# A change to a kernel

A Trainium2 kernel in raw Bass. Each change is traced through the code before it is run; then its result is given, and at the end why.

## The inputs

From the reference program:

~~~python
D_MODEL = 2048
BATCH = 1
SEQ = 256
DEPTH = 1
HEAD_DIM = 128
N_HEADS = D_MODEL // HEAD_DIM
H_A = N_HEADS // 2
H_B = N_HEADS - H_A
D_A = H_A * HEAD_DIM
D_B = H_B * HEAD_DIM
D_PROJ = 3 * D_A + 3 * D_B + H_B
DILATED_PATTERNS = ((128, 1), (512, 4), (2048, 16))
NUM_BUCKETS = 32
MAX_DISTANCE = 2048
FOX_BLOCK = 128
D_FF = ((8 * D_MODEL // 3 + 127) // 128) * 128
RMS_EPS = 1e-6
NEG_INF = -1e30
ATTN_SCALE = HEAD_DIM ** -0.5
kernel_name = "hybrid_dilated_fox_macaron"
_drawn_inputs = setup_inputs
def setup_inputs(seed: int = 0) -> dict:
    key = jax.random.key(seed)
    ks = jax.random.split(key, 17)
    f32 = jnp.float32
    def gain(k, shape):
        return (1.0 + 0.02 * jax.random.normal(k, shape)).astype(f32)
    x = jax.random.normal(ks[0], (BATCH, SEQ, D_MODEL), f32)
    ffn1_norm = gain(ks[1], (DEPTH, D_MODEL))
    ffn1_w_in = jax.random.normal(ks[2], (DEPTH, D_MODEL, 2 * D_FF), f32) * D_MODEL ** -0.5
    ffn1_w_out = jax.random.normal(ks[3], (DEPTH, D_FF, D_MODEL), f32) * D_FF ** -0.5
    mix_norm = gain(ks[4], (DEPTH, D_MODEL))
    w_in = jax.random.normal(ks[5], (DEPTH, D_MODEL, D_PROJ), f32) * D_MODEL ** -0.5
    q_norm_a = gain(ks[6], (DEPTH, HEAD_DIM))
    k_norm_a = gain(ks[7], (DEPTH, HEAD_DIM))
    q_norm_b = gain(ks[8], (DEPTH, HEAD_DIM))
    k_norm_b = gain(ks[9], (DEPTH, HEAD_DIM))
    forget_bias = (jnp.linspace(1.0, 4.0, H_B, dtype=f32)[None, :]
                   + 0.1 * jax.random.normal(ks[10], (DEPTH, H_B), f32))
    rel_bias_table = 0.5 * jax.random.normal(ks[11], (NUM_BUCKETS, H_A), f32)
    w_out = jax.random.normal(ks[12], (DEPTH, D_A + D_B, D_MODEL), f32) * (D_A + D_B) ** -0.5
    ffn2_norm = gain(ks[13], (DEPTH, D_MODEL))
    ffn2_w_in = jax.random.normal(ks[14], (DEPTH, D_MODEL, 2 * D_FF), f32) * D_MODEL ** -0.5
    ffn2_w_out = jax.random.normal(ks[15], (DEPTH, D_FF, D_MODEL), f32) * D_FF ** -0.5
    return {"x": x, "ffn1_norm": ffn1_norm, "ffn1_w_in": ffn1_w_in, "ffn1_w_out": ffn1_w_out,
            "mix_norm": mix_norm, "w_in": w_in, "q_norm_a": q_norm_a, "k_norm_a": k_norm_a,
            "q_norm_b": q_norm_b, "k_norm_b": k_norm_b, "forget_bias": forget_bias,
            "rel_bias_table": rel_bias_table, "w_out": w_out, "ffn2_norm": ffn2_norm,
            "ffn2_w_in": ffn2_w_in, "ffn2_w_out": ffn2_w_out}
def setup_inputs(seed=0):
    import zlib
    import numpy as np
    out = dict(_drawn_inputs(seed))
    spreads = {}
    factors = {'ffn1_norm': 6.069,
     'mix_norm': 6.224,
     'q_norm_a': 8.0,
     'k_norm_a': 8.0,
     'q_norm_b': 8.0,
     'k_norm_b': 8.0,
     'ffn2_norm': 7.337}
    for name, (base, spread) in spreads.items():
        noise = np.random.default_rng([zlib.crc32(name.encode()), seed]).standard_normal(out[name].shape)
        drawn = base * np.exp(spread * noise) if base else spread * noise
        out[name] = __import__('jax').numpy.asarray(drawn.astype(out[name].dtype))
    for name, factor in factors.items():
        out[name] = (out[name] * factor).astype(out[name].dtype)
    return out
~~~

## The kernel

This version passes the check below. Parts that the changes do not touch are left out, as marked.

~~~python
import math
from contextlib import ExitStack
import numpy as np
import concourse.bass as bass
from concourse import mybir
P = 128
D_MODEL, SEQ, HEAD_DIM = 2048, 256, 128
D_FF = ((8 * D_MODEL // 3 + 127) // 128) * 128
KT = D_MODEL // P
FT = D_FF // P
TB = SEQ // P
H_A = H_B = 8
# ... lines 13 to 18 left out
PATTERNS = ((128, 1), (512, 4), (2048, 16))
VEC = 384
W = 512
UNITS = -(-D_FF // W)
UNIT_W = [min(W, D_FF - W * j) for j in range(UNITS)]
IN_HALVES = KT // 2
N_OUT = D_MODEL // W
PASSES = 2
GROUPS = N_HEADS // 4
N_QKV = 3 * GROUPS
RAW_SLOTS, QKV_RAW_SLOTS, SLOTS, ACT_SLOTS = 6, 3, 4, 4
ACT_PAIRS = -(-FT // 2)
T1, B11, G0, T2, B21, T3, G1, B22, T4, U0 = 0, 2, 4, 6, 8, 10, 12, 14, 16, 18
UNIT_HALVES = 22
LOAD = {"B11": 0, "B12": 1, "B22": 2, "G0": 3, "B21": 4, "G1": 5, "U0": 6, "U1": 7}
IN, OUT = [0, 0], [0, 0]
IN_LEN = 2 * IN_HALVES + UNIT_HALVES * (UNITS - 1)
OUT[0] = IN[0] + IN_LEN
QKV = OUT[0] + PASSES * FT
WO = QKV + N_QKV * IN_HALVES
IN[1] = WO + N_OUT * IN_HALVES
OUT[1] = IN[1] + IN_LEN
END = OUT[1] + PASSES * FT
IN_P, OUT_P = [0, 0], [0, 0]
OUT_P[0] = 8 * UNITS
QKV_P = OUT_P[0] + PASSES * ACT_PAIRS
WO_P = QKV_P + N_QKV * 4
IN_P[1] = WO_P + N_OUT * 4
OUT_P[1] = IN_P[1] + 8 * UNITS
END_P = OUT_P[1] + PASSES * ACT_PAIRS
def unit_half(u, j):
    return IN[u] + (2 * IN_HALVES + UNIT_HALVES * (j - 1) if j else 0)
def raw_slot(n):
    for first, slots in ((OUT_P[1], RAW_SLOTS), (IN_P[1], RAW_SLOTS), (QKV_P, QKV_RAW_SLOTS), (OUT_P[0], RAW_SLOTS), (0, RAW_SLOTS)):
        if n >= first:
            return (n - first) % slots
RAW_FULL = {}
for _n in range(END_P):
    RAW_FULL[_n] = 16 * (1 + sum(1 for _m in range(_n) if raw_slot(_m) == raw_slot(_n)))
WO_ORDER = ([(0, i) for i in range(6)] + [(1, i) for i in range(6)] + [(0, 6), (0, 7), (1, 6), (1, 7)]
            + [(n, i) for n in (2, 3) for i in range(IN_HALVES)])
WO_DONE = [13, 15, 23, 31]
def logit_slot(head):
    return IN_HALVES * (3 * (head // 4) + 2) + 6 + 2 * (head % 4)
def layer(nc, io, out):
    f32, f32r = mybir.dt.float32, mybir.dt.float32r
    ALU, ACT, AX = mybir.AluOpType, mybir.ActivationFunctionType, mybir.AxisListType
    ctx = ExitStack()
    with ctx:
# ... lines 68 to 73 left out
        x = sb("x", [P, TB, D_MODEL])
# ... lines 75 to 77 left out
        whi = sb("whi", [P, SLOTS, 2 * W], f32r)
        wlo = sb("wlo", [P, SLOTS, 2 * W], f32r)
        raw_at = place[0]
        raw = sb("raw", [P, RAW_SLOTS, 4 * W])
        tsum_at = place[0]
        tsum = sb("tsum", [P, 4 * W])
        gset = sb("gset", [P, 2, TB, W])
        p1s = sb("p1s", [P, W])
# ... lines 86 to 88 left out
        ident = sb("ident", [P, P])
# ... lines 90 to 111 left out
        aw_hi = sb("aw_hi", [P, ACT_SLOTS, 2, SEQ], f32r)
        aw_lo = sb("aw_lo", [P, ACT_SLOTS, 2, SEQ], f32r)
# ... lines 114 to 123 left out
        mult = sb("mult", [P, 3 * P])
# ... lines 125 to 139 left out
        bank = [ctx.enter_context(nc.psum_tensor(f"bank{i}", [P, W], f32)) for i in range(8)]
        acc = [bank[4:6], bank[6:8]]
        turn_bank, logit_bank, probT_bank, o_bank = bank[0:4]
        out_banks = [bank[4:6], bank[6:8], bank[0:2], bank[2:4]]
# ... lines 144 to 155 left out
        def sem(name):
            return ctx.enter_context(nc.semaphore(name))
        raw_full = [sem(f"raw_full{s}") for s in range(RAW_SLOTS)]
        def piece_half(n, i, n_el):
            return raw[:, raw_slot(n), i * n_el:(i + 1) * n_el]
# ... lines 161 to 163 left out
        def act_slot(u, c, p):
            return ((PASSES * u + c) * ACT_PAIRS + p) % ACT_SLOTS
        weights_hi, weights_lo, weights_used = sem("weights_hi"), sem("weights_lo"), sem("weights_used")
        x_loaded = [sem(f"x_loaded{c}") for c in range(N_OUT)]
        gains_loaded, gains2_loaded, f_loaded, vec_loaded, mixer_loaded, vec_stored, vec_copied = (
            sem(n) for n in ("gains_loaded", "gains2_loaded", "f_loaded", "vec_loaded", "mixer_loaded", "vec_stored", "vec_copied"))
        small_set, ident_zero, ident_ready, table_warm = (sem(n) for n in ("small_set", "ident_zero", "ident_ready", "table_warm"))
        gains_psum, gains_ready, gqk_ready, vec_psum, vec_ready, wf_hi_ready, wf_ready, fT_ready = (
            sem(n) for n in ("gains_psum", "gains_ready", "gqk_ready", "vec_psum", "vec_ready", "wf_hi_ready", "wf_ready", "fT_ready"))
        x_updated, x_psum, x_hi, x_ready = (sem(n) for n in ("x_updated", "x_psum", "x_hi", "x_ready"))
        ss_done, xss_ready, xms_ready, rstd_ready = (sem(n) for n in ("ss_done", "xss_ready", "xms_ready", "rstd_ready"))
        silu_done, act_f_done, act_psum, act_copied, aw_hi_ready, aw_ready = (
            sem(n) for n in ("silu_done", "act_f_done", "act_psum", "act_copied", "aw_hi_ready", "aw_ready"))
        xg_ready, s_summed, s_hi, s_ready = (sem(n) for n in ("xg_ready", "s_summed", "s_hi", "s_ready"))
        sums_done, copied, w_done, gate_added, c11_done = (
            sem(n) for n in ("sums_done", "copied", "w_done", "gate_added", "c11_done"))
        sq_done, hss_ready, hms_ready, hr_ready, hsc_ready, qn_ready, qk_psum, qkT_ready, v_ready = (
            sem(n) for n in ("sq_done", "hss_ready", "hms_ready", "hr_ready", "hsc_ready", "qn_ready", "qk_psum", "qkT_ready", "v_ready"))
        f_psum, f_copied, f_added, f_z_ready, f_m_ready, f_exped, f_logged, nlf_ready = (
            sem(n) for n in ("f_psum", "f_copied", "f_added", "f_z_ready", "f_m_ready", "f_exped", "f_logged", "nlf_ready"))
        ncum_psum, ncum_ready, row_psum, d_built = (sem(n) for n in ("ncum_psum", "ncum_ready", "row_psum", "d_built"))
        logit_psum, logit_ready, max_ready, nmax_ready, exp_ready, den_ready, rden_ready, prob_ready = (
# ... lines 186 to 192 stand in the diff
            def free(n):
                for u in range(2):
                    if IN_P[u] <= n < OUT_P[u]:
                        j, i = (n - IN_P[u]) // 8, (n - IN_P[u]) % 8
                        if j == 0:
                            return weights_lo, IN[u] + 2 * i + 2
                        if i == LOAD["B11"]:
                            return sums_done, 4 * ((UNITS - 1) * u + j)
                        last = {LOAD["B21"]: B21, LOAD["B12"]: T3, LOAD["B22"]: B22, LOAD["G0"]: G0, LOAD["G1"]: G1, LOAD["U0"]: U0, LOAD["U1"]: U0 + 2}[i]
                        return weights_lo, unit_half(u, j) + last + 2
                    end = (QKV_P, END_P)[u]
                    if OUT_P[u] <= n < end:
                        c, q = (n - OUT_P[u]) // ACT_PAIRS, (n - OUT_P[u]) % ACT_PAIRS
                        return weights_lo, OUT[u] + FT * c + min(2 * q + 2, FT)
                return weights_lo, QKV + 2 * (n - QKV_P) + 2
            def piece(n, src, tiles, w):
                slot = raw_slot(n)
                before = [m for m in range(n) if raw_slot(m) == slot]
                if before:
                    sem_free, value = free(before[-1])
                    sp.wait_ge(sem_free, value)
                sp.dma_start(raw[:, slot, 0:tiles * w].rearrange("p (k f) -> p k f", k=tiles), src).then_inc(raw_full[slot], 16)
            x_rows = io["x"][0].rearrange("(b p) d -> p b d", p=P)
            for u in range(2):
                w_in = io[f"ffn{u + 1}_w_in"][0].rearrange("(k p) f -> p k f", p=P)
                w_out = io[f"ffn{u + 1}_w_out"][0].rearrange("(t p) d -> p t d", p=P)
                for j in range(UNITS):
                    n, w = IN_P[u] + 8 * j, UNIT_W[j]
                    gate, up = slice(W * j, W * j + w), slice(D_FF + W * j, D_FF + W * j + w)
                    if j == 0:
                        for q in range(4):
                            if u == 0:
# ... lines 225 to 231 stand in the diff
                        piece(n + LOAD["B11"], w_in[:, 8:12, up], 4, w)
                        piece(n + LOAD["B12"], w_in[:, 8:12, gate], 4, w)
                        piece(n + LOAD["B22"], w_in[:, 12:16, gate], 4, w)
                        piece(n + LOAD["G0"], w_in[:, 0:4, gate], 4, w)
                        piece(n + LOAD["B21"], w_in[:, 12:16, up], 4, w)
                        piece(n + LOAD["G1"], w_in[:, 4:8, gate], 4, w)
                        piece(n + LOAD["U0"], w_in[:, 0:4, up], 4, w)
                        piece(n + LOAD["U1"], w_in[:, 4:8, up], 4, w)
                n = OUT_P[u]
                for c in range(PASSES):
                    for t in range(0, FT, 2):
                        tiles = min(2, FT - t)
                        piece(n, w_out[:, t:t + tiles, 2 * W * c:2 * W * (c + 1)], tiles, 2 * W)
                        n += 1
                if u == 0:
                    w_mix = io["w_in"][0].rearrange("(k p) f -> p k f", p=P)
                    for g in range(GROUPS):
                        for r in range(3):
                            col = (g // 2) * 3 * D_A + r * D_A + (g % 2) * W
                            for q in range(4):
                                piece(n, w_mix[:, 4 * q:4 * q + 4, col:col + W], 4, W)
                                n += 1
                    w_o = io["w_out"][0].rearrange("(k p) d -> p k d", p=P)
                    for c, i in WO_ORDER[0::2]:
                        piece(n, w_o[:, 2 * i:2 * i + 4, W * c:W * c + W], 4, W)
# ... lines 257 to 263 stand in the diff
        def _(pool):
            pool.memset(neg_half[:], -0.5).then_inc(small_set, 1)
            pool.memset(warm[:], 0.0).then_inc(small_set, 1)
            pool.memset(ident[:], 0.0).then_inc(ident_zero, 1)
            pool.wait_ge(ident_zero, 1)
            pool.affine_select(out=ident[:], in_=ident[:], compare_op=ALU.not_equal, fill=1.0, base=0,
                               pattern=[[-1, P]], channel_multiplier=1).then_inc(ident_ready, 1)
# ... lines 271 to 277 left out
            def x_power(s):
                pool.wait_ge(xms_ready, s + 1)
                pool.tensor_tensor(rstd[:, s, :], xms[:, s, :], neg_half[:, 0:TB], ALU.pow).then_inc(rstd_ready, 1)
# ... lines 281 to 286 left out
            pool.wait_ge(weights_lo, OUT[0])
            pool.dma_start(wf[:], io["w_in"][0].rearrange("(k p) f -> p k f", p=P)[:, :, 6 * D_A:6 * D_A + H_B]).then_inc(f_loaded, 16)
            pool.dma_start(f_bias[:], io["forget_bias"].to_broadcast([P, H_B])).then_inc(f_loaded, 16)
            pool.dma_start(mult[:], io["c_mult"]).then_inc(mixer_loaded, 16)
            pool.dma_start(causal[:], io["c_causal"]).then_inc(mixer_loaded, 16)
            pool.dma_start(upper[:], io["c_upper"]).then_inc(mixer_loaded, 16)
            pool.wait_ge(weights_lo, QKV)
            pool.wait_ge(vec_copied, 16)
            for b in range(TB):
# ... lines 296 to 299 left out
            for m in range(2 * GROUPS):
                pool.wait_ge(hms_ready, m + 1)
                pool.tensor_tensor(hr[:], hms[:], neg_half[:].rearrange("p (b i) -> p b i", b=TB), ALU.pow).then_inc(hr_ready, 1)
            x_power(2)
        @block.tensor
        def _(pe):
            mm = nc.tensor.matmul
            def half(h, banks, ks, w, stationary, k_total):
                pe.wait_ge(weights_lo, h + 1)
                slot = h % SLOTS
                for i, k in enumerate(ks):
                    hi, lo = whi[:, slot, i * w:(i + 1) * w], wlo[:, slot, i * w:(i + 1) * w]
                    for b in range(TB):
                        tok = slice(b * P, (b + 1) * P)
                        mm(banks[b][:, 0:w], stationary[:, k, 0, tok], hi, start=k == 0, stop=False, skip_group_check=True)
                        mm(banks[b][:, 0:w], stationary[:, k, 0, tok], lo, start=False, stop=False, skip_group_check=True)
# ... lines 316 to 321 stand in the diff
                else:
                    pe.wait_ge(x_loaded[n], 16)
                before = 16 * s + 4 * (n if s else n - 1)
                if before > 0:
                    pe.wait_ge(x_ready, before)
                banks = x_turn_banks(s, n)
                for i in range(4):
                    for b in range(TB):
                        last = nc.tensor.transpose(banks[i // 2][:, (i % 2) * SEQ + b * P:(i % 2) * SEQ + (b + 1) * P],
                                                   x[:, b, (4 * n + i) * P:(4 * n + i + 1) * P], ident[:])
                last.then_inc(x_psum, 1)
            def act_turn(u, j):
                pe.wait_ge(act_f_done, 2 * (UNITS * u + j + 1))
                if UNITS * u + j:
                    pe.wait_ge(act_copied, ACT_PAIRS * u + 2 * j)
                banks = act_turn_banks(j)
                for i in range(UNIT_W[j] // P):
                    for b in range(TB):
                        last = nc.tensor.transpose(banks[i // 2][:, (i % 2) * SEQ + b * P:(i % 2) * SEQ + (b + 1) * P],
                                                   gset[:, j % 2, b, i * P:(i + 1) * P], ident[:])
                last.then_inc(act_psum, 1)
            def small_products():
                pe.wait_ge(gains2_loaded, 6 * 16)
                rows = 2 * KT + 4
                nc.tensor.transpose(bank[6][:, 0:rows], gain_rows2[:], ident[0:rows, 0:rows]).then_inc(gains_psum, 1)
                pe.wait_ge(vec_loaded, 48)
                mm(bank[7][0:H_A, 0:VEC], table[:], one_hot[:], start=True, stop=True).then_inc(vec_psum, 1)
            def form(h, bank_out, stationary, w, start):
                for i in range(2):
                    pe.wait_ge(weights_lo, h + i + 1)
                    slot = (h + i) % SLOTS
                    for k in range(2):
                        hi, lo = whi[:, slot, k * w:(k + 1) * w], wlo[:, slot, k * w:(k + 1) * w]
                        st_hi, st_lo = stationary(2 * i + k, 0), stationary(2 * i + k, 1)
                        mm(bank_out[:, 0:w], st_hi, hi, start=start and i == 0 and k == 0, stop=False, skip_group_check=True)
                        mm(bank_out[:, 0:w], st_hi, lo, start=False, stop=False, skip_group_check=True)
                        last = mm(bank_out[:, 0:w], st_lo, hi, start=False, stop=i == 1 and k == 1, skip_group_check=True)
                    last.then_inc(weights_used, 1)
            def plain(h, k, banks, starts, w, last_k):
                pe.wait_ge(weights_lo, h + 1)
                slot = h % SLOTS
                for i in range(2):
                    hi, lo = whi[:, slot, i * w:(i + 1) * w], wlo[:, slot, i * w:(i + 1) * w]
                    for b in range(TB):
                        tok = slice(b * P, (b + 1) * P)
                        mm(banks[b][:, 0:w], xs[:, k + i, 0, tok], hi, start=starts[b] and k + i == 0, stop=False, skip_group_check=True)
                        mm(banks[b][:, 0:w], xs[:, k + i, 0, tok], lo, start=False, stop=False, skip_group_check=True)
                        last = mm(banks[b][:, 0:w], xs[:, k + i, 1, tok], hi, start=False, stop=k + i == last_k, skip_group_check=True)
                last.then_inc(weights_used, 1)
            def plain_unit(u):
                Y, V, Z, X = unit_banks(0)
# ... lines 373 to 384 left out
            def unit(u, j):
                Y, V, Z, X = unit_banks(j)
# ... lines 387 to 408 left out
                form(base + B22, Z, lambda k, t: sf[:, 3, k, t, :], w, False)
                pe.wait_ge(w_done, first + 1)
                form(base + T4, Y, lambda k, t: xs[:, 12 + k, t, blk1], w, False)
                for i in range(4):
                    plain(base + U0 + i, 2 * i, (V, Y), (False, False), w, 7)
            def ffn_out(u):
# ... lines 415 to 421 stand in the diff
                        pe.wait_ge(weights_lo, h + 1)
                        for b in range(TB):
                            tok = slice(b * P, (b + 1) * P)
                            st_hi, st_lo = aw_hi[:, a, k % 2, tok], aw_lo[:, a, k % 2, tok]
                            for i in range(2):
                                hi, lo = whi[:, slot, i * W:(i + 1) * W], wlo[:, slot, i * W:(i + 1) * W]
                                mm(banks[i][b][:], st_hi, hi, start=k == 0, stop=False, skip_group_check=True)
                                mm(banks[i][b][:], st_hi, lo, start=False, stop=False, skip_group_check=True)
                                last = mm(banks[i][b][:], st_lo, hi, start=False, stop=k == FT - 1, skip_group_check=True)
                        last.then_inc(weights_used, 1)
                        if c == 0 and k == 3:
# ... lines 433 to 438 stand in the diff
                    pe.wait_ge(qkT_ready, 2 * m + r)
                for i in range(2):
                    for b in range(TB):
                        last = nc.tensor.transpose(turn_bank[:, i * SEQ + b * P:i * SEQ + (b + 1) * P],
                                                   qn[:, b, (2 * r + i) * P:(2 * r + i + 1) * P], ident[:])
                last.then_inc(qk_psum, 1)
            def forget_product():
                pe.wait_ge(wf_ready, 1)
                pe.wait_ge(x_ready, 32)
                for k in range(KT):
                    mm(o_bank[0:2 * H_B, 0:SEQ], wfs[:, k].rearrange("p a h -> p (a h)"), xs[:, k, 0, :], start=k == 0, stop=False,
                       skip_group_check=True)
                    last = mm(o_bank[0:H_B, 0:SEQ], wfs[:, k, 0, :], xs[:, k, 1, :], start=False, stop=k == KT - 1,
                              skip_group_check=True)
                last.then_inc(f_psum, 1)
            def forget_turn():
                pe.wait_ge(fT_ready, 1)
                for b in range(TB):
                    last = nc.tensor.transpose(o_bank[:, b * 2 * H_B:(b + 1) * 2 * H_B], fT[:, b * P:(b + 1) * P],
                                               ident[0:2 * H_B, 0:2 * H_B])
                last.then_inc(f_psum, 1)
            def forget_sums():
                pe.wait_ge(nlf_ready, 1)
                pe.wait_ge(mixer_loaded, 5 * 16)
                mm(o_bank[:, 0:H_B], upper[:, 0, 0:P], nlf[:, 0, :], start=True, stop=True, skip_group_check=True)
                mm(o_bank[:, H_B:2 * H_B], upper[:, 0, P:SEQ], nlf[:, 0, :], start=True, stop=False, skip_group_check=True)
                mm(o_bank[:, H_B:2 * H_B], upper[:, 1, P:SEQ], nlf[:, 1, :], start=False, stop=True,
                   skip_group_check=True).then_inc(ncum_psum, 1)
            def forget_rows(pair):
                for h in (2 * pair, 2 * pair + 1):
                    bank = (logit_bank, probT_bank)[h % 2]
                    if h > 1:
                        pe.wait_ge(d_built, h - 1)
                    mm(bank[:, 0:SEQ], nlf[:, 0, h:h + 1].to_broadcast([P, P]), upper[:, 0, :], start=True, stop=False,
                       skip_group_check=True)
                    mm(bank[:, P:SEQ], nlf[:, 1, h:h + 1].to_broadcast([P, P]), upper[:, 1, P:SEQ], start=False, stop=True,
                       skip_group_check=True).then_inc(row_psum, 1)
            def logits(head):
# ... lines 477 to 483 left out
                mm(logit_bank[:, P:3 * P], qT[:, i, P:2 * P], kT[:, i, :], start=True, stop=True,
                   skip_group_check=True).then_inc(logit_psum, 1)
            def prob_turn(head):
# ... lines 487 to 489 left out
                for c in range(3):
                    last = nc.tensor.transpose(probT_bank[:, c * P:(c + 1) * P], pnorm[:, head % 2, c * P:(c + 1) * P], ident[:])
                last.then_inc(probT_psum, 1)
            def weighted(head):
# ... lines 494 to 500 left out
                mm(o_bank[:, P:SEQ], vN[:, 1, col:col + P], pT[:, SEQ:3 * P], start=False, stop=True,
                   skip_group_check=True).then_inc(o_psum, 1)
# ... lines 503 to 527 left out
            def qkv():
                for t in range(IN_HALVES * N_QKV):
# ... lines 530 to 532 left out
                    half(QKV + t, acc[c % 2], (2 * hh, 2 * hh + 1), W, xs, KT)
                    between(t)
            def out_projection():
                for p, (n, i) in enumerate(WO_ORDER):
                    if n > 1 and i == 0:
                        pe.wait_ge(x_updated, 8 + 2 * (n - 1))
                    pe.wait_ge(mix_ready, 2 * i + 2)
                    half(WO + p, acc[n % 2], (2 * i, 2 * i + 1), W, mix, N_HEADS)
                    between(QKV - QKV + IN_HALVES * N_QKV + p)
# ... lines 542 to 551 stand in the diff
            ffn_out(0)
            qkv()
            out_projection()
            plain_unit(1)
            for j in range(1, UNITS):
                unit(1, j)
            ffn_out(1)
        @block.scalar
        def _(act_e):
            A = nc.scalar.activation
            def loaded(n):
                act_e.wait_ge(raw_full[raw_slot(n)], RAW_FULL[n])
            def split(h, src, n_el):
                if h >= SLOTS:
                    act_e.wait_ge(weights_used, h - SLOTS + 1)
                A(whi[:, h % SLOTS, 0:n_el], src, ACT.Copy).then_inc(weights_hi, 1)
            def mixer_split(t):
# ... lines 569 to 578 stand in the diff
            def x_squares(s, n):
                if s:
                    act_e.wait_ge(x_updated, 8 * (s - 1) + 2 * (n + 1))
                else:
                    act_e.wait_ge(x_loaded[n], 16)
                for b in range(TB):
                    if s or n:
                        act_e.wait_ge(ss_done, 8 * s + 2 * n + b - 1)
                    A(junk[:, b, :], x[:, b, n * W:(n + 1) * W], ACT.Square, accum_out=ss4[:, s, b, n:n + 1]).then_inc(ss_done, 1)
            def silu(u, j):
                Y, V, Z, X = unit_banks(j)
                w, s = UNIT_W[j], j % 2
                act_e.wait_ge(rstd_ready, 2 * u + 1)
                if j == 0:
                    act_e.wait_ge(weights_used, IN[u] + IN_HALVES)
                else:
                    act_e.wait_ge(gate_added, 2 * ((UNITS - 1) * u + j))
                for b in range(TB):
                    src = (Z, X)[b][:, 0:w] if j == 0 else gset[:, s, b, 0:w]
                    A(gset[:, s, b, 0:w], src, ACT.Silu, scale=rstd[:, 2 * u, b:b + 1]).then_inc(silu_done, 1)
            def act_copy(u, j):
# ... lines 600 to 602 left out
                tiles, banks = UNIT_W[j] // P, act_turn_banks(j)
                for i in range(0, tiles, 2):
                    n = min(2, tiles - i)
                    A(act[:, 4 * j + i:4 * j + i + n, :], banks[i // 2][:, 0:n * SEQ].rearrange("p (k s) -> p k s", k=n),
                      ACT.Copy).then_inc(act_copied, 1)
            def act_window_hi(u, c, p):
                tiles = min(2, FT - 2 * p)
                act_e.wait_ge(act_copied, ACT_PAIRS * u + p + 1)
                if p >= ACT_SLOTS:
                    act_e.wait_ge(weights_used, OUT[u] + FT * c + 2 * (p - ACT_SLOTS) + 2)
                elif c:
                    act_e.wait_ge(weights_used, OUT[u] + min(2 * (ACT_PAIRS - ACT_SLOTS + p) + 2, FT))
                else:
# ... lines 616 to 622 stand in the diff
                else:
                    act_e.dma_start(out[0, b * P:(b + 1) * P, n * W:(n + 1) * W], x[:, b, n * W:(n + 1) * W]).then_inc(stored, 16)
            def plain_unit(u):
# ... lines 626 to 647 stand in the diff
                first, w2 = (UNITS - 1) * u + j - 1, 2 * w
                act_e.wait_ge(sums_done, 4 * first + 1)
                for i in range(2):
                    split(base + T1 + i, tsum[:, i * w2:(i + 1) * w2], w2)
                loaded(n + LOAD["B11"])
                for i in range(2):
                    split(base + B11 + i, piece_half(n + LOAD["B11"], i, w2), w2)
                loaded(n + LOAD["G0"])
# ... lines 656 to 665 left out
                loaded(n + LOAD["B21"])
# ... lines 667 to 734 left out
            def exps(head):
                act_e.wait_ge(nmax_ready, head + 1)
                q = head % 2
                for b in range(TB):
                    c = slice(b * P, b * P + (b + 1) * P)
                    last = A(prob[:, q, c], prob[:, q, c], ACT.Exp, bias=nmx[:, q, b:b + 1],
# ... lines 741 to 800 left out
            for p in range(len(WO_ORDER)):
                mixer_split(IN_HALVES * N_QKV + p)
                mixer(IN_HALVES * N_QKV + p)
                for c in range(3):
                    if p == WO_DONE[c] + 7:
                        x_split_hi(2, c)
                    if p == WO_DONE[c] + 8:
                        x_squares(2, c)
# ... lines 809 to 813 left out
            store(3, 1)
        @block.vector
        def _(dve):
            V = nc.vector
            def split(h, src, n_el):
                dve.wait_ge(weights_hi, h + 1)
                V.tensor_tensor(wlo[:, h % SLOTS, 0:n_el], src, whi[:, h % SLOTS, 0:n_el].bitcast(f32),
# ... lines 821 to 829 stand in the diff
                                           gains[:, 16 * s + k:16 * s + k + 1], xs[:, k, 0, :].bitcast(f32),
                                           ALU.mult, ALU.subtract).then_inc(x_ready, 1)
            def form_inputs(u):
                dve.wait_ge(x_ready, 16 * (2 * u + 1))
                V.tensor_tensor(xg[:], xs[:, KT // 2:KT, 0, :].bitcast(f32), xs[:, KT // 2:KT, 1, :].bitcast(f32),
                                ALU.add).then_inc(xg_ready, 1)
            def form_sums(u):
                dve.wait_ge(xg_ready, u + 1)
                A11, A21, A12, A22 = xg[:, 0:4, 0:P], xg[:, 0:4, P:2 * P], xg[:, 4:8, 0:P], xg[:, 4:8, P:2 * P]
                V.tensor_tensor(A22, A21, A22, ALU.add).then_inc(s_summed, 1)
# ... lines 840 to 848 left out
            def x_stats(s):
                dve.wait_ge(ss_done, 8 * (s + 1))
                V.reduce_sum(xss[:, s, :], ss4[:, s, :, :], AX.X).then_inc(xss_ready, 1)
                dve.wait_ge(xss_ready, s + 1)
                V.tensor_scalar(xms[:, s, :], xss[:, s, :], 1.0 / D_MODEL, EPS, ALU.mult, ALU.add).then_inc(xms_ready, 1)
            def x_update(done, banks, n, factor):
                dve.wait_ge(weights_used, done)
                for b in range(TB):
                    V.scalar_tensor_tensor(x[:, b, n * W:(n + 1) * W], banks[b][:], factor, x[:, b, n * W:(n + 1) * W],
                                           ALU.mult, ALU.add).then_inc(x_updated, 1)
            def swiglu(u, j):
                Y, V_, Z, X = unit_banks(j)
                U, w, s = UNITS * u + j, UNIT_W[j], j % 2
                dve.wait_ge(weights_used, unit_half(u, j + 1) if j + 1 < UNITS else OUT[u])
                dve.wait_ge(rstd_ready, 2 * u + 1)
                dve.wait_ge(silu_done, 2 * U + 2)
                V.scalar_tensor_tensor(gset[:, s, 1, 0:w], Y[:, 0:w], rstd[:, 2 * u, 1:2], gset[:, s, 1, 0:w],
                                       ALU.mult, ALU.mult).then_inc(act_f_done, 1)
                if j:
                    V.tensor_tensor(p1s[:, 0:w], V_[:, 0:w], p1s[:, 0:w], ALU.add).then_inc(c11_done, 1)
                    dve.wait_ge(c11_done, (UNITS - 1) * u + j)
                up0 = p1s if j else V_
                V.scalar_tensor_tensor(gset[:, s, 0, 0:w], up0[:, 0:w], rstd[:, 2 * u, 0:1], gset[:, s, 0, 0:w],
                                       ALU.mult, ALU.mult).then_inc(act_f_done, 1)
            def act_window_lo(u, c, p):
                tiles, a = min(2, FT - 2 * p), act_slot(u, c, p)
                dve.wait_ge(aw_hi_ready, ACT_PAIRS * (PASSES * u + c) + p + 1)
                V.tensor_tensor(aw_lo[:, a, 0:tiles, :], act[:, 2 * p:2 * p + tiles, :], aw_hi[:, a, 0:tiles, :].bitcast(f32),
                                ALU.subtract).then_inc(aw_ready, 1)
            def small_values():
                dve.wait_ge(gains_psum, 2)
                V.tensor_copy(gains[:, KT:3 * KT + 4], bank[6][:, 0:2 * KT + 4]).then_inc(gains_ready, 1)
                dve.wait_ge(gains_ready, 2)
                for g in range(2):
                    q = 3 * KT + 2 * g
                    V.scalar_tensor_tensor(gqk[:, g:g + 1], gains[:, q:q + 1], SCALE, gains[:, q + 1:q + 2],
                                           ALU.mult, ALU.mult).then_inc(gqk_ready, 1)
                dve.wait_ge(vec_psum, 1)
                V.tensor_tensor(vec[:], bank[7][0:H_A, 0:VEC], vec_mask[:], ALU.add).then_inc(vec_ready, 1)
            def full(n):
                dve.wait_ge(raw_full[raw_slot(n)], RAW_FULL[n])
            def whole(n, w):
                return raw[:, raw_slot(n), 0:4 * w]
            def sum_t1(u, j):
# ... lines 893 to 895 left out
                if j > 1:
                    dve.wait_ge(weights_lo, unit_half(u, j - 1) + T4 + 2)
# ... lines 898 to 905 left out
            def sum_t2(u, j):
                n, w = IN_P[u] + 8 * j, UNIT_W[j]
                dve.wait_ge(sums_done, 4 * ((UNITS - 1) * u + j - 1) + 2)
                dve.wait_ge(weights_lo, unit_half(u, j) + B11 + 2)
                V.tensor_tensor(whole(n + LOAD["B11"], w), whole(n + LOAD["B12"], w), whole(n + LOAD["B11"], w),
                                ALU.add).then_inc(sums_done, 1)
            def sum_t4(u, j):
                n, w = IN_P[u] + 8 * j, UNIT_W[j]
                dve.wait_ge(sums_done, 4 * ((UNITS - 1) * u + j - 1) + 3)
                V.tensor_tensor(tsum[:, 0:4 * w], whole(n + LOAD["B21"], w), whole(n + LOAD["B11"], w),
                                ALU.subtract).then_inc(sums_done, 1)
# ... lines 917 to 931 stand in the diff
                        form_splits(u)
                    if u == 0 and i == 14:
                        small_values()
                sum_t1(u, 1)
                sum_t3(u, 1)
            def unit(u, j):
                Y, V_, Z, X = unit_banks(j)
# ... lines 939 to 959 left out
                V.tensor_tensor(gset[:, s, 1, 0:w], Y[:, 0:w], gset[:, s, 1, 0:w], ALU.add).then_inc(w_done, 1)
# ... lines 961 to 965 left out
                V.tensor_tensor(gset[:, s, 1, 0:w], X[:, 0:w], gset[:, s, 1, 0:w], ALU.add).then_inc(gate_added, 1)
# ... lines 967 to 970 left out
                V.tensor_tensor(gset[:, s, 0, 0:w], Z[:, 0:w], gset[:, s, 0, 0:w], ALU.add).then_inc(gate_added, 1)
# ... lines 972 to 994 left out
            def head_sums(m):
# ... lines 996 to 998 left out
                V.tensor_scalar(hms[:], hss[:], 1.0 / HEAD_DIM, EPS, ALU.mult, ALU.add).then_inc(hms_ready, 1)
            def head_norm(m):
                c = 3 * (m // 2) + m % 2
                dve.wait_ge(hr_ready, m + 1)
                V.tensor_tensor(hsc[:], hr[:], rstd[:, 1, :].rearrange("p (b a) -> p b a", a=1).to_broadcast([P, TB, 4]),
                                ALU.mult).then_inc(hsc_ready, 1)
# ... lines 1005 to 1022 left out
            def forget_tiles(pair):
# ... lines 1024 to 1028 left out
                for h in (2 * pair, 2 * pair + 1):
                    dve.wait_ge(row_psum, h + 1)
                    for b in range(TB):
                        lo, hi = b * P, b * P + (b + 1) * P
                        last = V.scalar_tensor_tensor(dmat[:, H_A + h, lo:hi], (logit_bank, probT_bank)[h % 2][:, 0:(b + 1) * P],
                                                      ncum[:, b, h:h + 1], causal[:, lo:hi], ALU.subtract, ALU.add)
                    last.then_inc(d_built, 1)
            def softmax_max(head):
# ... lines 1037 to 1042 left out
                for b in range(TB):
                    last = V.reduce_max(mx[:, q, b:b + 1], prob[:, q, b * P:b * P + (b + 1) * P], AX.X)
                last.then_inc(max_ready, 1)
                dve.wait_ge(max_ready, head + 1)
                V.tensor_scalar(nmx[:, q, :], mx[:, q, :], -1.0, None, ALU.mult).then_inc(nmax_ready, 1)
            def softmax_norm(head):
                q = head % 2
                dve.wait_ge(exp_ready, head + 1)
                if head < H_A:
                    for b in range(TB):
                        c = slice(b * P, b * P + (b + 1) * P)
                        last = V.scalar_tensor_tensor(prob[:, q, c], prob[:, q, c], 1.0, mult[:, c], ALU.mult, ALU.mult,
                                                      accum_out=den[:, q, b:b + 1])
                    last.then_inc(den_ready, 1)
# ... lines 1057 to 1061 left out
                for b in range(TB):
                    c = slice(b * P, b * P + (b + 1) * P)
                    last = V.tensor_scalar(pnorm[:, q, c], prob[:, q, c], rden[:, q, b:b + 1], None, ALU.mult)
                last.then_inc(prob_ready, 1)
# ... lines 1066 to 1068 left out
            def mixer(t):
# ... lines 1070 to 1087 left out
                if t == 14:
                    dve.wait_ge(f_logged, 1)
                    V.tensor_tensor(nlf[:], f_e[:], f_r[:], ALU.add).then_inc(nlf_ready, 1)
# ... lines 1091 to 1101 left out
            V.tensor_copy(gains[:, 0:KT], bank[0][:, 0:KT]).then_inc(gains_ready, 1)
# ... lines 1103 to 1110 left out
            for p in range(len(WO_ORDER)):
                mixer_split(IN_HALVES * N_QKV + p)
                mixer(IN_HALVES * N_QKV + p)
                for c in range(3):
                    if p == WO_DONE[c] + 4:
                        x_update(WO + WO_DONE[c] + 1, acc[c % 2], c, 1.0)
                    if p == WO_DONE[c] + 7:
                        x_split_lo(2, c)
            plain_unit(1)
# ... lines 1120 to 1127 stand in the diff
    large = exact + (np.log(np.maximum(d, np.float32(1)) / np.float32(exact)) / np.float32(math.log(MAX_DISTANCE / exact))
                     * np.float32(NUM_BUCKETS - exact)).astype(np.int32)
    return np.where(np.arange(SEQ) < exact, np.arange(SEQ), np.minimum(large, NUM_BUCKETS - 1))
def constants():
    dist = np.arange(SEQ)
    count = sum(((dist % d == 0) & (dist <= w)).astype(np.float32) for w, d in PATTERNS)
    one_hot = np.zeros((NUM_BUCKETS, VEC), np.float32)
    vec_mask = np.full((H_A, VEC), MASKED, np.float32)
    for d, bucket in enumerate(buckets()):
        if count[d]:
# ... lines 1138 to 1141 left out
    c_mult = np.where(delta >= 0, count[np.maximum(delta, 0)], 0).astype(np.float32)
    c_causal = np.where(delta >= 0, 0, MASKED).astype(np.float32)
    j = np.arange(TB)[None, :, None] * P + np.arange(P)[:, None, None]
    c_upper = (j <= np.arange(SEQ)[None, None, :]).astype(np.float32)
    return {"c_one_hot": one_hot, "c_vec_mask": vec_mask, "c_mult": c_mult, "c_causal": c_causal, "c_upper": c_upper}
def kernel(**inputs):
# ... lines 1148 to 1151 left out
    io = {name: nc.dram_tensor(name, a.shape, mybir.dt.from_np(a.dtype), kind="ExternalInput").ap() for name, a in arrays.items()}
# ... lines 1153 to 1156 left out
~~~

## The check

Each version is built for the chip and then run in the instruction-level simulator with its race detector on. The run must end, and the outputs must be finite and agree with the reference within bounds. A version can fail by a data race, a semaphore race, a deadlock, NaN or inf, wrong values, a read of memory that it has not written, or a refusal by the build. The simulator fills memory that was never written with NaN and refuses most reads of bytes that still belong to an earlier tile.

## Change 1, to the kernel above

~~~diff
--- before.py
+++ after.py
@@ -186,7 +186,7 @@
             sem(n) for n in ("logit_psum", "logit_ready", "max_ready", "nmax_ready", "exp_ready", "den_ready", "rden_ready", "prob_ready"))
         probT_psum, probT_ready, o_psum, mix_hi, mix_ready = (
             sem(n) for n in ("probT_psum", "probT_ready", "o_psum", "mix_hi", "mix_ready"))
-        stored = sem("stored")
+        stored, bank_done, first_half = sem("stored"), sem("bank_done"), sem("first_half")
         block = ctx.enter_context(nc.Block())
         @block.sync
         def _(sp):
@@ -225,7 +225,12 @@
                                 sp.dma_start(x[:, :, q * W:(q + 1) * W], x_rows[:, :, q * W:(q + 1) * W]).then_inc(x_loaded[q], 16)
                             elif q == 3:
                                 sp.wait_ge(logit_ready, N_HEADS)
-                            piece(n + q, w_in[:, 4 * q:4 * q + 4, gate], 4, w)
+                            if u == 0 and q == 0:
+                                for i in range(2):
+                                    sp.dma_start(raw[:, 0, 2 * i * w:2 * (i + 1) * w].rearrange("p (k f) -> p k f", k=2),
+                                                 w_in[:, 2 * i:2 * i + 2, gate]).then_inc((first_half, raw_full[0])[i], 16)
+                            else:
+                                piece(n + q, w_in[:, 4 * q:4 * q + 4, gate], 4, w)
                         for q in range(4):
                             piece(n + 4 + q, w_in[:, 4 * q:4 * q + 4, up], 4, w)
                     else:
@@ -257,7 +262,7 @@
                         n += 1
             assert n == END_P
             for c in (2, 3):
-                sp.wait_ge(x_updated, 8 * 2 + 2 * c + 1)
+                sp.wait_ge(x_updated, 8 * 2 + 4 + c - 1)
                 sp.dma_start(out[0, 0:P, c * W:(c + 1) * W], x[:, 0, c * W:(c + 1) * W]).then_inc(stored, 16)
             sp.wait_ge(stored, 6 * 16)
         @block.gpsimd
@@ -316,6 +321,9 @@
                         last = mm(banks[b][:, 0:w], stationary[:, k, 1, tok], hi, start=False, stop=k == k_total - 1,
                                   skip_group_check=True)
                 last.then_inc(weights_used, 1)
+            def wake(count):
+                for i in range(count):
+                    nc.tensor.transpose(bank[1][:, (i % 4) * P:(i % 4 + 1) * P], ident[:], ident[:])
             def x_turn(s, n):
                 if s:
                     pe.wait_ge(x_updated, 8 * (s - 1) + 2 * (n + 1))
@@ -415,7 +423,8 @@
                 for c in range(PASSES):
                     banks = out_banks[2 * c:2 * c + 2]
                     pe.wait_ge(act_copied, ACT_PAIRS * u + (2 * UNITS if c else 2 * (UNITS - 1)))
-                    for k in range(FT):
+                    ends = FT - 3 if u == 1 and c == 1 else FT
+                    for k in range(ends):
                         h = OUT[u] + FT * c + k
                         slot, a = h % SLOTS, act_slot(u, c, k // 2)
                         pe.wait_ge(aw_ready, ACT_PAIRS * (PASSES * u + c) + k // 2 + 1)
@@ -433,6 +442,21 @@
                             act_turn(u, UNITS - 1)
                         if c == 1 and u == 0 and k in (4, 8):
                             x_turn(1, k // 4 - 1)
+                    if ends < FT:
+                        pe.wait_ge(aw_ready, 2 * PASSES * ACT_PAIRS)
+                    for b in range(TB if ends < FT else 0):
+                        tok = slice(b * P, (b + 1) * P)
+                        for i in range(2):
+                            for k in range(ends, FT):
+                                h = OUT[u] + FT * c + k
+                                slot, a = h % SLOTS, act_slot(u, c, k // 2)
+                                pe.wait_ge(weights_lo, h + 1)
+                                st_hi, st_lo = aw_hi[:, a, k % 2, tok], aw_lo[:, a, k % 2, tok]
+                                hi, lo = whi[:, slot, i * W:(i + 1) * W], wlo[:, slot, i * W:(i + 1) * W]
+                                mm(banks[i][b][:], st_hi, hi, start=False, stop=False, skip_group_check=True)
+                                mm(banks[i][b][:], st_hi, lo, start=False, stop=False, skip_group_check=True)
+                                last = mm(banks[i][b][:], st_lo, hi, start=False, stop=k == FT - 1, skip_group_check=True)
+                            last.then_inc(bank_done, 1)
             def qk_turn(m, r):
                 pe.wait_ge(qn_ready, 2 * (m + 1))
                 if m or r:
@@ -542,10 +566,13 @@
                     for c in range(3):
                         if p == WO_DONE[c] + 3:
                             x_turn(2, c)
+            pe.wait_ge(ident_ready, 1)
+            wake(8)
             pe.wait_ge(gains_loaded, 16)
-            pe.wait_ge(ident_ready, 1)
             nc.tensor.transpose(bank[0][:, 0:KT], gain_rows[:], ident[0:KT, 0:KT]).then_inc(gains_psum, 1)
+            wake(4)
             x_turn(0, 0)
+            wake(16)
             plain_unit(0)
             for j in range(1, UNITS):
                 unit(0, j)
@@ -569,10 +596,10 @@
                 n = QKV_P + t // 2
                 loaded(n)
                 split(QKV + t, piece_half(n, t % 2, 2 * W), 2 * W)
-            def x_split_hi(s, n):
+            def x_split_hi(s, n, part=range(4)):
                 act_e.wait_ge(x_psum, 4 * s + n + 1)
                 banks = x_turn_banks(s, n)
-                for i in range(4):
+                for i in part:
                     k = 4 * n + i
                     A(xs[:, k, 0, :], banks[i // 2][:, (i % 2) * SEQ:(i % 2 + 1) * SEQ], ACT.Copy,
                       scale=gains[:, 16 * s + k:16 * s + k + 1]).then_inc(x_hi, 1)
@@ -616,7 +643,7 @@
                     act_e.wait_ge(weights_used, unit_half(u, UNITS - 1) + B22 + 2)
                 A(aw_hi[:, act_slot(u, c, p), 0:tiles, :], act[:, 2 * p:2 * p + tiles, :], ACT.Copy).then_inc(aw_hi_ready, 1)
             def store(n, b=None):
-                act_e.wait_ge(x_updated, 8 * 2 + 2 * n + (2 if b is None else b + 1))
+                act_e.wait_ge(x_updated, 8 * 2 + (2 * n + 2 if b is None else 4 + 2 * b + n - 1))
                 if b is None:
                     act_e.dma_start(out[0].rearrange("(b p) d -> p b d", p=P)[:, :, n * W:(n + 1) * W],
                                     x[:, :, n * W:(n + 1) * W]).then_inc(stored, 16)
@@ -626,22 +653,29 @@
                 w2 = 2 * UNIT_W[0]
                 for i in range(2 * IN_HALVES):
                     n = IN_P[u] + i // 2
-                    if u == 0 and i in (0, 2, 3, 4):
-                        x_split_hi(0, max(0, i - 1))
-                    loaded(n)
+                    if u == 0 and i == 0:
+                        x_split_hi(0, 0, (0, 1))
+                    if u == 0 and 2 <= i < 8:
+                        x_split_hi(0, i // 2, (0, 1) if i % 2 == 0 else (2, 3))
+                    if u == 0 and i == 0:
+                        act_e.wait_ge(first_half, 16)
+                    else:
+                        loaded(n)
                     split(IN[u] + i, piece_half(n, i % 2, w2), w2)
-                    if u == 0 and i >= 7 and i < 11:
-                        x_squares(0, i - 7)
+                    if u == 0 and i == 0:
+                        x_split_hi(0, 0, (2, 3))
+                    if u == 0 and i >= 8 and i < 12:
+                        x_squares(0, i - 8)
                     if u == 1 and i == 6:
                         x_squares(2, 3)
                     if u == 1 and i == 7:
                         x_split_hi(2, 3)
-                    if i == 12:
-                        silu(u, 0)
                     if i == 13:
                         for f in range(4):
                             act_e.wait_ge(s_summed, 4 * u + (1, 3, 3, 4)[f])
                             A(sf[:, f, :, 0, :], s_sum(f), ACT.Copy).then_inc(s_hi, 1)
+                    if i == 14:
+                        silu(u, 0)
             def unit(u, j):
                 Y, V, Z, X = unit_banks(j)
                 base, n, w, s = unit_half(u, j), IN_P[u] + 8 * j, UNIT_W[j], j % 2
@@ -821,9 +855,9 @@
                                 ALU.subtract).then_inc(weights_lo, 1)
             def mixer_split(t):
                 split(QKV + t, piece_half(QKV_P + t // 2, t % 2, 2 * W), 2 * W)
-            def x_split_lo(s, n):
+            def x_split_lo(s, n, part=range(4)):
                 banks = x_turn_banks(s, n)
-                for i in range(4):
+                for i in part:
                     k = 4 * n + i
                     dve.wait_ge(x_hi, 16 * s + 4 * n + 2 * (i // 2) + 2)
                     V.scalar_tensor_tensor(xs[:, k, 1, :], banks[i // 2][:, (i % 2) * SEQ:(i % 2 + 1) * SEQ],
@@ -917,15 +951,20 @@
             def plain_unit(u):
                 w2 = 2 * UNIT_W[0]
                 for i in range(2 * IN_HALVES):
-                    if u == 0 and i in (0, 2, 3, 4):
-                        x_split_lo(0, max(0, i - 1))
+                    if u == 0 and i == 0:
+                        x_split_lo(0, 0, (0, 1))
+                    if u == 0 and 2 <= i < 8:
+                        x_split_lo(0, i // 2, (0, 1) if i % 2 == 0 else (2, 3))
                     split(IN[u] + i, piece_half(IN_P[u] + i // 2, i % 2, w2), w2)
+                    if u == 0 and i == 0:
+                        x_split_lo(0, 0, (2, 3))
                     if u == 1 and i == 3:
                         x_update(IN[1], acc[1], 3, 1.0)
                     if u == 1 and i == 7:
                         x_split_lo(2, 3)
+                    if i == 12:
+                        x_stats(2 * u)
                     if i == 11:
-                        x_stats(2 * u)
                         form_inputs(u)
                         form_sums(u)
                     if i == 13:
@@ -1120,8 +1159,11 @@
             for j in range(1, UNITS):
                 unit(1, j)
             ffn_out(1)
-            x_update(END, out_banks[2], 2, 0.5)
-            x_update(END, out_banks[3], 3, 0.5)
+            for b in range(TB):
+                for n in (2, 3):
+                    dve.wait_ge(bank_done, 2 * b + n - 1)
+                    V.scalar_tensor_tensor(x[:, b, n * W:(n + 1) * W], out_banks[n][b][:], 0.5, x[:, b, n * W:(n + 1) * W],
+                                           ALU.mult, ALU.add).then_inc(x_updated, 1)
 def buckets():
     d = np.arange(SEQ, dtype=np.float32)
     exact = NUM_BUCKETS // 2
~~~

### Trace

1. Hunks in order.
 - Semaphores `bank_done` and `first_half` are added.
 - SP: piece 0 is split into two DMAs into `raw[:,0]`, one on `first_half`, one on `raw_full[0]`.
 - SP: the final store waits on `x_updated` are renumbered.
 - PE: `wake` transposes `ident` into `bank[1]`.
 - PE `ffn_out`: the last three k of u=1, c=1 go bank by bank, with `bank_done` in place of `weights_used`.
 - PE start: `ident_ready` is waited first and three `wake` calls are added.
 - ACT: `x_split_hi` takes a `part`; `store` is renumbered; `plain_unit` is re-timed for x splits, squares and silu.
 - DVE: `x_split_lo` takes a `part`; `plain_unit` is re-timed, with `x_stats` at i=12; the last updates wait on `bank_done`.

2. Piece 0. With w=512, the DMAs fill columns 0:1024 (`first_half`) and 1024:2048 (`raw_full[0]`). ACT i=0 waits `first_half` 16 and reads `piece_half(0,0,1024)`, columns 0:1024. At i=1 `loaded(0)` waits `raw_full[0]` 16, and RAW_FULL[0] is 16, for columns 1024:2048. Each semaphore has one DMA in flight, so the hazard in the Trainium skill's DMA page about two DMAs sharing a semaphore does not arise. DVE `split` waits `weights_hi` h+1, which follows the ACT wait. The next user of slot 0 is piece 6; `free(0)` gives `weights_lo` 2, after both halves were read. Piece 0 had no predecessor, so skipping `piece` drops no wait. Closed.

3. Final FFN numbers. D_FF=5504, FT=43, ACT_PAIRS=22, `ends`=40. The tail has k=40,41,42, with h=END-3..END-1 in three different slots of four. The `aw` pairs are p=20 and 21: (3*22+20)%4=2 and 87%4=3, distinct. `aw_ready` 88 is exactly 2*2*22, the full count.
 Does anything wait for the missing three `weights_used` increments? PE reaches END-3. `split(END-1)` needs END-4. `act_window_hi` at p=21 needs OUT+43+36, that is k≤35. The old `x_update(END, ...)` waits are gone. No starvation.

4. Tail banks. For c=1, `banks[0]` is bank 0:2 and `banks[1]` is bank 2:4. The PE order is bank0 (count 1), bank2 (2), bank1 (3), bank3 (4). DVE waits `2*b+n-1`: b0n2 is 1 and reads `out_banks[2][0]`=bank0; b0n3 is 2, bank2; b1n2 is 3, bank1; b1n3 is 4, bank3. They agree. DVE reads a finished bank while PE writes another, so no collision. The increment sits on the matmul, and the TensorE page states matmuls complete in program order, so earlier terms are included. Each bank gets k 0..39, then 40..42 with start=False: the same sum.

5. `x_updated` is 16+4=20 after columns 0 and 1, then 21 (b0,n2), 22 (b0,n3), 23 (b1,n2), 24 (b1,n3). SP waits 16+4+c-1: 21, 22, and stores rows 0:P. `store(n,1)` waits 16+4+2+n-1: 23, 24. `store(n)` whole waits 18 and 20. `stored` reaches 6*16 with two whole stores, two from SP and two halves. `store(3,1)` is printed; its fellow is left out but not altered.

6. `wake`. ident is fp32 [P,P] and waited for; the output is 128 fp32 columns of `bank[1]`, a legal transpose. Can a reader of bank1 be hurt? The first two calls precede `x_turn(0,0)` and nothing printed reads bank1 then. `wake(16)` follows `x_turn(0,0)`: if that turn used bank1, its data would be overwritten while ACT reads it. `x_turn_banks` is left out. However, the gains transpose lands in `bank[0]`, `x_turn(0,0)` has no wait on the DVE copy of it (`before` is -4), and the kernel passes, so that pair excludes bank0. Pairs elsewhere are 0:2, 2:4, 4:6, 6:8, so bank1 is probably outside too, but this is inferred, not printed. A later start=True matmul on the same queue overwrites the waste.

7. Split x. ACT order: x_hi tiles 0,1; split 0; tiles 2,3; split 1; then for i=2..7 two tiles of n=i//2 before split i. DVE mirrors it. DVE waits `4n+2(i//2)+2`: 2, 4, then 6, 8, ... up to 16, each met after both tiles of that bank were read by ACT, so ACT and DVE stay off one bank at a time. Half t multiplies tiles 2t,2t+1, which DVE writes before `split(t)`; the half's `weights_lo` wait alone covers them.
 
8. Deadlock? x tiles now finish at i=7 instead of i=4, and `split(h)` waits `weights_used` h-3. By these waits of the splits alone, x_ready 8 needs no PE half; x_ready 12 needs half 0; x_ready 16 needs halves 0 to 2 (split 6). `x_turn(0,2)` waits x_ready 4 and `x_turn(0,3)` waits 8, both free of halves as far as the splits' waits go. The passing schedule forced `x_turn(0,3)` onto PE before half 4, and it is now needed only by i=6. A PE wait in the left-out lines of `plain_unit` would have to ask far ahead of its tiles to form a cycle. The place of `small_products` (banks 6, 7) is left out too; DVE takes it at i=14.

9. Squares and statistics. `x_squares(0,0..3)` come at ACT i=8..11; DVE `x_stats(0)` at i=12 waits `ss_done` 8. For u=1, `ss_done` 24 comes from i=6. ACT i=13 waits `s_summed`, made at DVE i=11 without any ACT need beyond split 11. `silu` at i=14 waits `rstd_ready` 2u+1, from DVE i=12 through Pool; DVE i=12 needs only split 12. `form_splits` needs `s_hi`, now issued ahead of silu. No cycle.
 Moving silu past split 14: unit 1's halves come after split 15, still behind silu in ACT order, so Z and X are not overwritten sooner than that.

10. One ordering is loosened: `form_inputs` at DVE i=11 no longer follows `x_stats`, so its `xg` write is unordered with the last write of `junk` by `x_squares(0,3)`. That matters only if the two share bytes; their allocation is left out. `form_inputs` itself waits `x_ready` 16 and reads `xs`, complete by i=7.

11. Weighing. Every printed count, bank and slot agrees. The riskiest access is `wake(16)` into bank1 next to `x_turn(0,0)`, inferred safe from `bank[0][:, 0:KT]`; the tail banks are closed by `dve.wait_ge(bank_done, 2 * b + n - 1)`. The residual risk is in unseen bank and overlay choices. The forecast is that the version passes.

Verdict before the run: it passes the check (chance of passing: 85 in 100).

### Result

The version passed the check. It also gave the right result on a Trainium2 chip.

## Why change 1 passed

A near version failed with a semaphore race:

~~~text
SemaphoreRace: Activation (I-10288) waits for semaphore $100 raw_full0 >= 16, which can be met by SP (I-111) (incremented it to 16) and also by SP (I-112) (incremented it to 32): on hardware the wait may pass after either.
~~~

From that version to this one:

~~~diff
--- before.py
+++ after.py
@@ -55,5 +55,5 @@
 RAW_FULL = {}
 for _n in range(END_P):
-    RAW_FULL[_n] = 16 * (1 + (raw_slot(_n) == raw_slot(0)) + sum(1 for _m in range(_n) if raw_slot(_m) == raw_slot(_n)))
+    RAW_FULL[_n] = 16 * (1 + sum(1 for _m in range(_n) if raw_slot(_m) == raw_slot(_n)))
 WO_ORDER = ([(0, i) for i in range(6)] + [(1, i) for i in range(6)] + [(0, 6), (0, 7), (1, 6), (1, 7)]
             + [(n, i) for n in (2, 3) for i in range(IN_HALVES)])
@@ -187,5 +187,5 @@
         probT_psum, probT_ready, o_psum, mix_hi, mix_ready = (
             sem(n) for n in ("probT_psum", "probT_ready", "o_psum", "mix_hi", "mix_ready"))
-        stored, bank_done = sem("stored"), sem("bank_done")
+        stored, bank_done, first_half = sem("stored"), sem("bank_done"), sem("first_half")
         block = ctx.enter_context(nc.Block())
         @block.sync
@@ -229,5 +229,5 @@
                                 for i in range(2):
                                     sp.dma_start(raw[:, 0, 2 * i * w:2 * (i + 1) * w].rearrange("p (k f) -> p k f", k=2),
-                                                 w_in[:, 2 * i:2 * i + 2, gate]).then_inc(raw_full[0], 16)
+                                                 w_in[:, 2 * i:2 * i + 2, gate]).then_inc((first_half, raw_full[0])[i], 16)
                             else:
                                 piece(n + q, w_in[:, 4 * q:4 * q + 4, gate], 4, w)
@@ -659,5 +659,5 @@
                         x_split_hi(0, i // 2, (0, 1) if i % 2 == 0 else (2, 3))
                     if u == 0 and i == 0:
-                        act_e.wait_ge(raw_full[0], 16)
+                        act_e.wait_ge(first_half, 16)
                     else:
                         loaded(n)
~~~

Piece 0 is loaded by two DMAs, and ACT wants only columns 0:1024 for its first split. The line that keeps this right is `.then_inc((first_half, raw_full[0])[i], 16)`: each half has its own semaphore. ACT's `act_e.wait_ge(first_half, 16)` can be met only by the first DMA, and `loaded(0)` at i=1 waits `raw_full[0]` for 16, which only the second DMA supplies. DVE's splits follow through `weights_hi`.

The near version put both increments on `raw_full[0]`, waited `raw_full[0]` for 16, and raised every slot-0 target by 16. The message names that wait (`raw_full0 >= 16`, I-10288) and two SP increments, I-111 to 16 and I-112 to 32; these are likely the two half DMAs. The message names the effect: a wait may pass after either of two increments when the one it did not count is ordered neither after the wait nor after the increments it counted. The DMA page of the Trainium skill gives the mechanism: a DMA's 16 is the sum of separate engine completions, and two DMAs in flight on one semaphore can fill a count before the earlier has landed. `split(0)` could then read columns not yet loaded.

With one DMA per semaphore at that point, RAW_FULL[0] returns to 16. The next slot-0 load, piece 6, waits `weights_lo` 2, after both halves were split.

The trace in hindsight. Step 2 decided it: one DMA per semaphore, with 16 on `first_half` and 16 on `raw_full[0]`, is exactly what separates this version from the near one. Step 6 guessed at `x_turn_banks`; step 8 rested on unseen waits in PE's `plain_unit`; step 10 on an unseen allocation of `junk` and `xg`. Step 7's "alone covers them" leans on DVE order, for which no line was quoted. The pass and the chip's right result settle the deadlock doubt for this build and show no damage from `wake(16)` or from `form_inputs` no longer following `x_stats`; they do not print the banks or the allocation.

To carry over. When one load is split into two DMAs so that a consumer can start on the first half, check that every increment of the early wait's semaphore that the wait does not count is ordered after the wait or after the increments it counts, and that the later wait's target matches what remains on the other semaphore.
